# A change to a kernel

A Trainium2 kernel in Tile. Each change is traced through the code before it is run; then its result is given, and at the end why.

## The inputs

From the reference program:

~~~python
D_MODEL = 1024
BATCH = 1
SEQ = 2048
DEPTH = 1
CHUNK = 64
EPS = 1e-6
HEAD_DV = 64
MIX_W = D_MODEL
RET_W = MIX_W // 4
GLA_W = MIX_W // 4
HG_W = MIX_W - RET_W - GLA_W
RET_HEADS = RET_W // HEAD_DV
HG_HEADS = HG_W // HEAD_DV
GLA_HEADS = GLA_W // HEAD_DV
RET_DK = 64
HG_DK = 64
GLA_DK = HEAD_DV // 2
RET_KW = RET_HEADS * RET_DK
HG_FD = HG_HEADS * HG_DK
GLA_KW = GLA_HEADS * GLA_DK
GLA_RANK = 16
GLA_GATE_NORM = 16.0
ROPE_BASE = 10000.0
D_FF = 256 * ((8 * D_MODEL // 3 + 255) // 256)
CONV_W = 3
IN_SIZES = (RET_KW, RET_KW, RET_W, RET_W,
            HG_FD, HG_FD, HG_W, HG_W,
            GLA_KW, GLA_KW, GLA_W, GLA_W, GLA_RANK)
N_IN = sum(IN_SIZES)
kernel_name = "hybrid_ret_hgrn2_gla_convffn_adaln"
_drawn_inputs = setup_inputs
def setup_inputs(seed: int = 0) -> dict:
    key = jax.random.key(seed)
    ks = jax.random.split(key, 15)
    f32 = jnp.float32
    def nrm(k, shape, s):
        return jax.random.normal(k, shape, f32) * s
    return {
        "x": nrm(ks[0], (BATCH, SEQ, D_MODEL), 1.0),
        "c": nrm(ks[1], (BATCH, D_MODEL), 1.0),
        "w_in": nrm(ks[2], (DEPTH, D_MODEL, N_IN), D_MODEL ** -0.5),
        "w_gla_up": nrm(ks[3], (DEPTH, GLA_RANK, GLA_KW), GLA_RANK ** -0.5),
        "b_gla": nrm(ks[4], (DEPTH, GLA_KW), 0.01),
        "lb_logits": nrm(ks[5], (DEPTH, HG_FD), 0.5),
        "head_gain": 1.0 + nrm(ks[6], (DEPTH, MIX_W), 0.02),
        "w_out": nrm(ks[7], (DEPTH, MIX_W, D_MODEL), MIX_W ** -0.5),
        "w_ada": nrm(ks[8], (DEPTH, D_MODEL, 6 * D_MODEL), 0.5 * D_MODEL ** -0.5),
        "b_ada": nrm(ks[9], (DEPTH, 6 * D_MODEL), 0.01),
        "w_up": nrm(ks[10], (DEPTH, D_MODEL, 2 * D_FF), D_MODEL ** -0.5),
        "conv_w": nrm(ks[11], (DEPTH, CONV_W, 2 * D_FF), CONV_W ** -0.5),
        "conv_b": nrm(ks[12], (DEPTH, 2 * D_FF), 0.01),
        "w_down": nrm(ks[13], (DEPTH, D_FF, D_MODEL), D_FF ** -0.5),
        "final_gain": 1.0 + nrm(ks[14], (D_MODEL,), 0.02),
    }
def setup_inputs(seed=0):
    import zlib
    import numpy as np
    out = dict(_drawn_inputs(seed))
    spreads = {}
    factors = {'b_gla': 25.135,
     'head_gain': 71.122,
     'b_ada': 4.607,
     'conv_b': 106.994,
     'final_gain': 22.307}
    for name, (base, spread) in spreads.items():
        noise = np.random.default_rng([zlib.crc32(name.encode()), seed]).standard_normal(out[name].shape)
        drawn = base * np.exp(spread * noise) if base else spread * noise
        out[name] = __import__('jax').numpy.asarray(drawn.astype(out[name].dtype))
    for name, factor in factors.items():
        out[name] = (out[name] * factor).astype(out[name].dtype)
    return out
~~~

## The kernel

This version passes the check below. Parts that the changes do not touch are left out, as marked.

~~~python
import heapq
import math
from contextlib import ExitStack
import concourse.bass as bass
import concourse.tile as tile
from concourse import mybir
from concourse._compat import with_exitstack
F32 = mybir.dt.float32
F32R = mybir.dt.float32r
I32 = mybir.dt.int32
U32 = mybir.dt.uint32
AF = mybir.ActivationFunctionType
ALU = mybir.AluOpType
PSUM = bass.MemoryType.PSUM
P = 128
D = 1024
SEQ = 2048
KD = D // P
TB = 512
NB = SEQ // TB
NCH = TB // P
# ... lines 22 to 25 left out
EPS = 1e-6
FCH = [2] * 11
NSB = 2
SB = 2 * TB
ORDER = [("h", 0), ("g", 0), ("h", 1), ("h", 2), ("h", 3), ("r", 0), ("r", 1)]
KTILES = [t for kind, u in ORDER for t in {"h": [2 + u], "g": [6, 7], "r": [u]}[kind]]
V_BADA, V_BGLA, V_LB, V_HG, V_CW, V_CB, V_FG, NV = 0, 48, 49, 53, 61, 193, 237, 245
C_ID, C_CAUS, C_QD, C_KD, C_GC, C_ONE, C_SELH, C_SELG, NC_ = 0, 128, 256, 260, 264, 266, 267, 269, 273
MAGIC = float(0x5F3759DF)
NA4 = 8
NRAW = 2
# ... lines 37 to 43 stand in the diff
FIRST_GAP = 8.0
PAIR_GAP = (5.2, 6.4)
RIDE = (2.4, 7.4, 2), (3.8, 9.0, 2)
STAT_GAP, STAT_LAND, NORM_GAP = 2.4, 3.0, 2.0
class Clock:
    def __init__(self):
        self.t, self.n, self.due, self.line, self.busy = 0.0, 0, [], [], False
        self.riders, self.banks = [], [0.0, 0.0]
    def take(self, hold):
        self.banks = [self.banks[1], self.t + hold]
    def free(self, n):
        return all(t <= self.t for t in self.banks[:n])
    def at(self, us, fn):
        heapq.heappush(self.due, (self.t + us, self.n, fn))
        self.n += 1
    def ride(self, fn, soon, late, n=0):
        ticket = [fn]
        def go():
            if ticket and self.free(n):
                ticket.pop()()
            elif ticket:
                self.riders.append(go)
        def alone():
            if ticket and self.free(n):
                ticket.pop()()
            elif ticket:
                self.at(0.4, alone)
        self.at(soon, lambda: self.riders.append(go))
        self.at(late, alone)
# ... lines 73 to 77 left out
        t, _, fn = heapq.heappop(self.due)
        self.t = max(self.t, t)
        fn()
    def adv(self, us):
        self.t += us
# ... lines 83 to 87 left out
    def chain(self, gen, us):
        def step():
            for gap in gen:
# ... lines 91 to 96 left out
                else:
                    self.at(gap, step)
                    return
        self.line.append((self.t + us, step))
        self._start()
    def _start(self):
        if not self.busy and self.line:
            self.busy = True
            t, step = self.line.pop(0)
            self.at(max(0.0, t - self.t), step)
@with_exitstack
def trunk(ctx, tc, xT, vecs, cvec, cst, rope, msk, wada, win, walow, wgla, wout, wup, wdown, out):
# ... lines 109 to 111 left out
    sb = lambda n, b: ctx.enter_context(tc.tile_pool(name=n, bufs=b))
    ph = sb("h", 1)
    pa = sb("a4", NA4)
# ... lines 115 to 118 left out
    pu = mix.enter_context(tc.tile_pool(name="unit", bufs=2))
    p1 = mix.enter_context(tc.tile_pool(name="const1", bufs=1))
    pp = ctx.enter_context(tc.tile_pool(name="ps", bufs=1, space=PSUM))
# ... lines 122 to 127 left out
    def tiled(out, lhs, rhs, start=True, stop=True, m=32):
        for g in range(0, P, m):
            T.matmul(out[g:g + m], lhs[:, g:g + m], rhs(g) if callable(rhs) else rhs, start=start, stop=stop)
    early_ps = acc_ps
    def late_ps(name, hold=2.0):
        clock.take(hold)
        return pp.tile([P, 512], F32, tag="late", name=name, bufs=2)
# ... lines 135 to 140 left out
    V, S, G, T = nc.vector, nc.scalar, nc.gpsimd, nc.tensor
# ... lines 142 to 146 left out
    causal = c_all[:, C_CAUS:C_CAUS + P]
# ... lines 148 to 154 left out
        for _ in range(3):
# ... lines 156 to 160 left out
    lg = vec[:, V_LB:V_LB + 4]
    e = small("lbe", 4)
    V.tensor_tensor(e[:], lg, lg, op=ALU.subtract)
# ... lines 164 to 169 left out
    c_act = pa.tile([P, D], F32, tag="a4k", name="c_act")
# ... lines 171 to 176 left out
    def ada_load(m, early):
        if early:
            raw = pa.tile([P, D], F32, tag="a4k", name=f"wada{m}")
# ... lines 180 to 183 left out
    def ada(m, raw=None):
# ... lines 185 to 188 left out
        if m == 47:
            held[0] -= 1
    held = [1]
    def room(n):
        while held[0] + n > NA4:
            yield 1.0
        held[0] += n
# ... lines 196 to 207 left out
    def ada_next():
# ... lines 209 to 211 left out
        if m is not None:
            raw = p1.tile([P, D], F32, tag="wada", name=f"wada{m}", bufs=1)
            nc.sync.dma_start(raw[:], wada[m])
            loaded.append((m, raw))
    def piece(src, name, key, both=False, ahead=50, tags=(("whi", 3), ("wlo", 3))):
        ada_next()
        with tc.high_priority(offset=ahead):
            hi, lo = (pw.tile([P, 1024], F32R, tag=t, name=n + name, bufs=bufs) for n, (t, bufs) in zip("hl", tags))
# ... lines 220 to 234 left out
    def split3(ps, lhs, rhs, first, last, more=False):
        T.matmul(ps, lhs[0], rhs[0], start=first, stop=False, skip_group_check=more)
        T.matmul(ps, lhs[0], rhs[1], start=False, stop=False, skip_group_check=more)
        T.matmul(ps, lhs[1], rhs[0], start=False, stop=last, skip_group_check=more)
# ... lines 239 to 245 left out
        ps = acc_ps("ps" + name)
# ... lines 247 to 252 left out
    def tf_gemm(name, i):
        if name in ready:
            return ready.pop(name)
        pss = [acc_ps(f"ps{name}_{j}") for j in range(NCH // 2)]
        for half in range(2):
            hi, lo = piece(win[i + half], f"{name}_{half}", f"i{i + half}")
            for c in range(NCH):
                o = pss[c // 2][:, (c % 2) * 256:(c % 2) * 256 + 256]
                for kk in range(4):
                    k = half * 4 + kk
                    sl = slice(kk * 256, (kk + 1) * 256)
                    cs = slice(c * P, (c + 1) * P)
# ... lines 265 to 269 left out
    def tf512(name, i):
        pss = [acc_ps(f"ps{name}_{c}") for c in range(NCH)]
        for q4 in range(4):
# ... lines 273 to 288 left out
            for c in range(NCH):
                cs = slice(c * P, (c + 1) * P)
# ... lines 291 to 297 left out
    def rstd(acc, name, bc, then, bank=None, gap=4.5):
        bank = bank or late_ps
# ... lines 300 to 342 left out
        for _ in range(n):
            T.matmul(bank[:, 0:256], ident, c_all[:, 0:256], start=True, stop=True, skip_group_check=True)
    def startup():
# ... lines 346 to 357 left out
                t = [pa.tile([P, 1024], F32R, tag="a4k", name=n + name) for n in "hl"]
# ... lines 359 to 367 left out
        def low_sum(name, j):
# ... lines 369 to 372 left out
            T.matmul(ps[:], minus[:], hi[:, sl], start=False, stop=True)
        def low_out(name, j):
            S.copy(W[name][1][:, j * 512:(j + 1) * 512], halves.pop((name, j))[:])
# ... lines 376 to 387 left out
        pc_ = late_ps("ct")
        T.transpose(pc_[:, 0:KD], c_row[:], ident[0:KD, 0:KD])
        cs, cc = small("csig", KD), small("ccol", KD)
        S.activation(cs[:], pc_[:, 0:KD], AF.Sigmoid)
        V.tensor_tensor(cc[:], pc_[:, 0:KD], cs[:], op=ALU.mult)
        cb = [lev_ps(f"cb{j}") for j in range(2)]
        for k in range(KD):
            T.matmul(cb[k // 4][:, (k % 4) * P:(k % 4 + 1) * P], cc[:, k:k + 1].to_broadcast([P, P]), ident, start=True, stop=True)
        minus = pt.tile([P, P], F32R, tag="te", name="minus", bufs=NTE)
        acc = new_acc("n1_0")
        for k in range(KD):
            sumsq(acc, x[k], k, "n1_0_", room=tmp)
        for j in range(2):
            S.copy(c_act[:, j * 512:(j + 1) * 512], cb[j][:])
        S.mul(minus[:], ident, -1.0)
        cond(8)
        ps = late_ps("ssn1_0")
        for c in range(NCH):
            T.matmul(ps[:, c:c + 1], acc[:, c * P:(c + 1) * P], ones, start=True, stop=True)
# ... lines 407 to 412 left out
        ps = late_ps("bcn1_0")
        for c in range(NCH):
            T.matmul(ps[:, c * P:(c + 1) * P], r[:, c:c + 1].to_broadcast([P, P]), ident, start=True, stop=True)
# ... lines 416 to 419 left out
        S.copy(bc[:], ps[:])
        pf, pq = acc_ps("pshfh0_0"), acc_ps("pshqh0_0")
        pv = [acc_ps(f"psvgh0_0_{j}") for j in range(NCH // 2)]
        def put(kind, k, w):
            two = (0, 1) if w == 0 else (0,)
            if kind in "fq":
                sl = slice(k * P, (k + 1) * P)
                for p in two:
                    T.matmul((pf if kind == "f" else pq)[:], W[kind][w][:, sl], h[k][:, p, :],
                             start=k == 0 and w == 0 and p == 0, stop=k == KD - 1 and w == 1, skip_group_check=True)
            else:
                sl = slice((k % 4) * 256, (k % 4 + 1) * 256)
                for c in range(NCH):
                    for p in two:
                        T.matmul(pv[c // 2][:, (c % 2) * 256:(c % 2) * 256 + 256], h[k][:, p, c * P:(c + 1) * P],
# ... lines 435 to 445 left out
        for k, (ld, first, then, wl, wc) in enumerate(plan):
# ... lines 447 to 474 left out
    def norm1_stat(b):
# ... lines 476 to 488 left out
        for k in range(KD + 2):
            clock.at(2.0 * k, lambda k=k: part(k))
# ... lines 491 to 500 left out
    def new_qbd(name, n=64):
        q = p1.tile([P, 2, TB], F32, tag="qbd", name="qb" + name, bufs=3)
        for r0 in range(0, P, n):
            G.memset(q[r0:r0 + n, 1 - r0 // n % 2, :], 0.0)
# ... lines 505 to 507 left out
    kc_ = p1.tile([P, TB], F32, tag="kc", name="kc")
    def tok_tiles(name):
        return (pu.tile([P, NCH, P], F32, tag="v", name="v" + name, bufs=3),
                pu.tile([P, NCH, P], F32, tag="sg", name="sg" + name, bufs=3))
    def tok_evac(vsg, pss):
        v, sg = vsg
        for j, ps in enumerate(pss):
            p3 = ps[:].rearrange("p (c n) -> p c n", n=256)
            c2 = slice(2 * j, 2 * j + 2)
            S.copy(v[:, c2, :], p3[:, :, 0:P])
            S.activation(sg[:, c2, :], p3[:, :, P:256], AF.Sigmoid)
            marked(V.tensor_tensor(sg[:, c2, :], sg[:, c2, :], p3[:, :, P:256], op=ALU.mult))
    def tok_evac4(vsgs, pss, at, first=None):
        for c, ps in enumerate(pss):
            if first:
                first(c, ps)
            for i, (v, sg) in enumerate(vsgs):
                a = at + 256 * i
                gate = ps[:, a + P:a + 256]
                S.copy(v[:, c, :], ps[:, a:a + P])
                S.activation(sg[:, c, :], gate, AF.Sigmoid)
                marked(V.tensor_tensor(sg[:, c, :], sg[:, c, :], gate, op=ALU.mult))
    def post(o, sg, name):
# ... lines 531 to 535 left out
        V.tensor_scalar(ms[:], ms[:], 1.0 / 64, EPS, op0=ALU.mult, op1=ALU.add)
        rs = small("ors" + name)
        newton(ms, rs, 8)
        V.tensor_tensor(o8, o8, rs[:].unsqueeze(2).to_broadcast([P, 8, 64]), op=ALU.mult)
        marked(V.tensor_tensor(o[:], o[:], sg[:], op=ALU.mult))
    def transposed(b, pos, o, name):
        ps = late_ps("oT" + name, 2.4)
        for c in range(NCH):
            T.transpose(ps[:, c * P:(c + 1) * P], o[:, c, :], ident)
        oT = pa.tile([P, 2, TB], F32R, tag="a4k", name="oT" + name)
        g = vec[:, V_HG + pos:V_HG + pos + 1]
        with tc.high_priority(offset=CHAIN):
# ... lines 548 to 554 stand in the diff
            cs = slice(c * 64, c * 64 + 64)
            T.matmul(pss[hh][g:g + 64, cs], lhs, rhs, start=(hh, g) not in begun, stop=True, skip_group_check=True)
            begun.add((hh, g))
        for c in range(NCH):
            for g in (0, 64):
# ... lines 560 to 570 stand in the diff
            S.copy(Sc[:, 0, :], Sst[:])
        for n, u in enumerate(us):
            last = n == len(us) - 1
            dst = Sst[:] if last else Sc[:, n + 1, :]
            if b == 0 and n == 0:
                V.tensor_copy(dst, u)
            elif not last or b < NB - 1:
                V.scalar_tensor_tensor(dst, Sc[:, n, :] if n else Sst[:], decay(n), u, op0=ALU.mult, op1=ALU.add)
        return Sc
    LEVELS = [1, 2, 4, 8, 16, 32]
    EOFF = {2: 0, 4: 256, 8: 384, 16: 448, 32: 480, 64: 496}
    def decays(f, e):
        cur, tree = f[:], []
        for s in LEVELS:
            ev = cur.rearrange("p (n t) -> p n t", t=2)
            tree.append(ev)
            nn = TB // (2 * s)
            cur = e[:, EOFF[2 * s]:EOFF[2 * s] + nn]
            V.tensor_tensor(cur, ev[:, :, 0], ev[:, :, 1], op=ALU.mult)
        return tree, cur
    def gated(name, b, ui, pos, kq, q, decay, subs, qk, sel):
        Sst = states[ui]
        tree, cur = decay
# ... lines 594 to 604 stand in the diff
        nh = 2 * len(subs)
        def faded(li):
            s, ev = LEVELS[li], tree[li]
            nn = TB // (2 * s)
            qv = q[:].rearrange("p h (n t s) -> p h n t s", t=2, s=s)[:, :, :, 1, :]
            kv = kq[:].rearrange("p (n t s) -> p n t s", t=2, s=s)[:, :, 0, :]
            def of_q():
                return V.tensor_tensor(qv, qv, ev[:, :, 0:1].unsqueeze(1).to_broadcast([P, 2, nn, s]), op=ALU.mult)
            def of_k():
                return V.tensor_tensor(kv, kv, ev[:, :, 1:2].to_broadcast([P, nn, s]), op=ALU.mult)
            of_q()
            marked(of_k())
        def ahead(li):
            s = LEVELS[li]
            S.copy(qc[:].rearrange("p h (n s) -> p h n s", s=s),
                   q[:].rearrange("p h (n t s) -> p h n t s", t=2, s=s)[:, :, :, 1, :])
            S.copy(kc_[:], kq[:])
        def level(li, first):
# ... lines 623 to 625 left out
            for c in range(NCH):
                for k0 in [g for g in range(0, P, 32) if g % w < max(s, 32)]:
                    at = c * P + k0 // w * w
                    n, p0 = (c, k0) if s <= 16 else (c // 2, k0 + s * (c % 2))
                    for ps, rs in zip(pss, parts):
                        if first:
                            rhs = qc[rs, :, at // 2:(at + w) // 2].rearrange("p h (n s) -> p h n s", s=s)
                        else:
                            rhs = q[rs, :, at:at + w].rearrange("p h (n t s) -> p h n t s", t=2, s=s)[:, :, :, 1, :]
                        T.matmul(ps[p0:p0 + 32, o + n * w:o + (n + 1) * w].rearrange("p (h n s) -> p h n s", h=2, s=s),
                                 (kc_ if first else kq)[rs, c * P + k0:c * P + k0 + 32], rhs, start=True, stop=True)
        def laid(li, first):
            s = LEVELS[li]
            w = max(32, 2 * s)
            cols = slice(0, 128) if first else slice(128, 256)
            for ps, at, near in zip(pss, attns, nears):
                if s <= 16:
                    mk = m_all[:, 16 * li:16 * li + 16].rearrange("p (n s) -> p n s", s=s)
                    V.copy_predicated(near[:].rearrange("p a (n t s) -> p a n t s", t=2, s=s)[:, :, :, 1, :],
                                      mk.unsqueeze(1).to_broadcast([P, 8, 16 // s, s]),
                                      ps[:, cols].rearrange("p (a n s) -> p a n s", a=8, s=s))
                else:
# ... lines 648 to 659 stand in the diff
        yield FIRST_GAP
        for li in range(0, 6, 2):
            pss = [lev_ps(f"lv{name}_{li}") for _ in parts]
            if li == 0:
                dots = pss[0][:, 256:512]
                for c in range(NCH):
                    tiled(dots[:, c * nh:(c + 1) * nh], qk[:, c * P:(c + 1) * P], sel)
            level(li, True)
            level(li + 1, False)
            with tc.high_priority(offset=CHAIN):
                faded(li + 1)
                if li < 4:
                    ahead(li + 2)
                if li == 0:
                    pairs = dots[:, 0:NCH * nh].rearrange("p (a n) -> p a n", n=len(subs))
                    for i, near in enumerate(nears):
                        V.copy_predicated(near[:], m_all[:, 80:112].unsqueeze(1).to_broadcast([P, 8, 32]),
                                          pairs[:, :, i:i + 1].to_broadcast([P, 8, 32]))
# ... lines 678 to 681 left out
            adv(2 * ML)
            if li:
                clock.pick()
            if li == 4:
                yield None
            yield PAIR_GAP[two]
        ps = lev_ps("kT" + name)
        for c in range(NCH):
            T.transpose(ps[:, c * P:(c + 1) * P], kq[:, c * P:(c + 1) * P], ident)
        kT = pu.tile([P, NCH, P], F32, tag="kT", name="kT" + name, bufs=1)
        with tc.high_priority(offset=CHAIN):
            S.copy(kT[:].rearrange("p c n -> p (c n)"), ps[:])
        adv(MT)
        yield RIDE[0]
        pss = [late_ps(f"u{name}_{n}") for n in range(2)]
        for c in range(NCH):
            m = 32 if two else 64
            for g in range(0, P, m):
                for n, ps in enumerate(pss):
                    rs = slice(64 * n, 64 * n + 64)
                    T.matmul(ps[g:g + m, c * 64:c * 64 + 64], kT[rs, c, g:g + m],
                             subs[g // 32 % len(subs)][1][rs, c, g // 64 * 64:g // 64 * 64 + 64], start=True, stop=True)
        us = pu.tile([P, NCH, 2, 64], F32, tag="us", name="us" + name, bufs=1)
        with tc.high_priority(offset=CHAIN):
            for n, ps in enumerate(pss):
                S.copy(us[:, :, n, :], ps[:, 0:256].rearrange("p (c e) -> p c e", e=64))
            Sc = carry(b, Sst, [us[:, n // 2, n % 2, :] for n in range(8)], lambda n: cur[:, n:n + 1])
        adv(ML)
        yield RIDE[1]
        os = []
        for i, (rows, v, sg) in enumerate(subs):
            if i:
                yield RIDE[1]
# ... lines 715 to 721 stand in the diff
                    S.copy(o[:, :, hh * 64:hh * 64 + 64], ps[:, 0:256].rearrange("p (c e) -> p c e", e=64))
# ... lines 723 to 729 stand in the diff
            while not clock.free(1):
                yield 0.4
            transposed(b, pos + i, o, f"{name}_{i}")
            adv(MT)
    def unit_h(b, u, pos):
        nm = f"h{b}_{u}"
        kq = pu.tile([P, TB], F32, tag="k", name="k" + nm, bufs=3)
        f = pu.tile([P, TB], F32, tag="f", name="f" + nm, bufs=3)
        e = pu.tile([P, TB], F32, tag="e", name="e" + nm)
        ps = cf_gemm("hf" + nm, 4 * u + 1)
        sf, sn = tmp("sf" + nm), tmp("sn" + nm)
# ... lines 741 to 744 left out
        ps = cf_gemm("hq" + nm, 4 * u)
# ... lines 746 to 753 left out
        for hh, (r0, r1) in enumerate(rows):
            S.copy(q[r0:r1, hh, :], sq[r0:r1, :])
        decay = decays(f, e)
        subs = [(rows, *tok_tiles(nm))]
        clock.chain(gated(nm, b, u, pos, kq, q, decay, subs, qk, selh), 7.5 if b == u == 0 else 4.5)
        tok_evac(subs[0][1:], tf_gemm("vg" + nm, 4 * u + 2))
    alow = p1.tile([P, KD, 32], F32R, tag="alow", name="alow")
    gup = p1.tile([32, P], F32, tag="gup", name="gup")
    def gla_weights():
        raw = pt.tile([P, KD, 16], F32, tag="te", name="alraw", bufs=NTE)
        nc.sync.dma_start(raw[:], walow)
        last = [S.copy(alow[:, :, 0:16], raw[:]).ins,
# ... lines 766 to 769 left out
    def unit_g(b, pos):
        nm = f"g{b}"
        kq = pu.tile([P, TB], F32, tag="k", name="k" + nm, bufs=3)
        f = pu.tile([P, TB], F32, tag="f", name="f" + nm, bufs=3)
        e = pu.tile([P, TB], F32, tag="e", name="e" + nm)
        ps = acc_ps("al" + nm)
        for k in range(KD):
            T.matmul(ps[0:32, :], alow[:, k, :], h[k][:, 0, :], start=(k == 0), stop=False)
            T.matmul(ps[0:32, :], alow[:, k, :], h[k][:, 1, :], start=False, stop=(k == KD - 1))
            adv(2 * M512)
        al = tmp("al" + nm, (32, TB))
        S.copy(al[:], ps[0:32, :])
        ps = cf_gemm("ak" + nm, 17)
        S.mul(kq[:], ps[:], 32.0 ** -0.5)
        ps = cf_gemm("aq" + nm, 16)
        qs = tmp("q" + nm)
        S.copy(qs[:], ps[:])
        ps = early_ps("z" + nm)
        T.matmul(ps[:], gup[:], al[:], start=True, stop=True)
        adv(4 * M512)
# ... lines 790 to 800 left out
        subs = []
        q = new_qbd(nm, 32)
        for i in range(2):
            rows = [(32 * i, 32 * i + 32), (64 + 32 * i, 96 + 32 * i)]
            for r0, r1 in rows:
                S.copy(q[r0:r1, i, :], qs[r0:r1, :])
            subs.append((rows, *tok_tiles(f"{nm}_{i}")))
        clock.chain(gated(nm, b, 4, pos, kq, q, decay, subs, qk, selg), 12.5)
        pss = tf512(f"vg{nm}", 18)
        tok_evac4([sub[1:] for sub in subs], pss, 0)
    rots = {}
    def unit_r(b, r, pos):
        nm = f"r{b}_{r}"
        if r == 0:
            rots[b] = pu.tile([P, NCH, 2, 32], F32, tag="rope", name="rope" + nm, bufs=1)
            nc.sync.dma_start(rots[b][:], rope[b])
        cos, sin = (rots[b][:, :, i, :] for i in range(2))
        kk = pu.tile([P, NCH, P], F32, tag="kk", name="kk" + nm)
        kc = pu.tile([P, TB], F32, tag="k", name="kc" + nm, bufs=3)
        q = p1.tile([P, 2, TB], F32, tag="qbd", name="q" + nm, bufs=3)
        vsg = tok_tiles(nm)
        pss = tf512("qkvg" + nm, 22 + 4 * r)
        a, bb = ([tmp(f"{n}{i}{nm}") for i in range(2)] for n in ("ra", "rb"))
        def qk(c, ps):
            for i in range(2):
                S.copy(a[i][:, c * P:(c + 1) * P], ps[:, i * P:(i + 1) * P])
        tok_evac4([vsg], pss, 256, qk)
        s4 = sin.unsqueeze(2).to_broadcast([P, NCH, 2, 32])
        for x, y in zip(a, bb):
# ... lines 830 to 834 left out
            V.tensor_tensor(x8, x8, cos.unsqueeze(2).to_broadcast([P, NCH, 4, 32]), op=ALU.mult)
# ... lines 836 to 838 left out
        V.tensor_tensor(kk[:].rearrange("p c (h n) -> p c h n", n=64),
                        a[1][:].rearrange("p (c h n) -> p c h n", c=NCH, n=64),
                        kd.unsqueeze(1).unsqueeze(3).to_broadcast([P, NCH, 2, 64]), op=ALU.mult)
        clock.chain(retention(nm, b, r, pos, a[0], kk, kc, q, vsg), 14.5 if b < 3 else 11.0)
    def retention(nm, b, r, pos, a, kk, kc, q, vsg):
        v, sg = vsg
        Sst = states[5 + r]
        gc = c_all[:, C_GC + r:C_GC + r + 1]
        qps, kps = lev_ps("qT" + nm), lev_ps("kT" + nm)
        for c in range(NCH):
            T.transpose(qps[:, c * P:(c + 1) * P], a[:, c * P:(c + 1) * P], ident)
        for c in range(NCH):
            T.transpose(kps[:, c * P:(c + 1) * P], kk[:, c, :], ident)
        qn = pu.tile([P, TB], F32, tag="f", name="qn" + nm, bufs=3)
        with tc.high_priority(offset=CHAIN):
            S.copy(kc[:], kps[:])
            S.copy(q[:, 0, :], qps[:])
            S.activation(qn[:], qps[:], AF.Copy, scale=gc)
        ps = late_ps("u" + nm)
        for c in range(NCH):
            tiled(ps[:, c * 64:c * 64 + 64], kk[:, c, :], lambda g: v[:, c, g:g + 64], m=64)
        with tc.high_priority(offset=CHAIN):
            Sc = carry(b, Sst, [ps[:, c * 64:c * 64 + 64] for c in range(NCH)], lambda n: gc)
        adv(2 * MT + ML)
        yield 3.5
        yield from room(1)
        at = pa.tile([P, 8 * P], F32, tag="a4k", name="at" + nm)
        pss = [lev_ps(f"sc{nm}_{hh}") for hh in range(2)]
        for c in range(NCH):
            for ps, r0 in zip(pss, (0, 64)):
                cs = slice(c * P, (c + 1) * P)
                T.matmul(ps[:, cs], kc[r0:r0 + 64, cs], q[r0:r0 + 64, 0, cs], start=True, stop=True)
        with tc.high_priority(offset=CHAIN):
            for hh, ps in enumerate(pss):
                V.tensor_tensor(at[:].rearrange("p (c h n) -> p c h n", c=NCH, h=2)[:, :, hh, :],
                                ps[:].rearrange("p (c n) -> p c n", n=P),
                                causal.unsqueeze(1).to_broadcast([P, NCH, P]), op=ALU.mult)
# ... lines 876 to 882 stand in the diff
            for hh, ps in enumerate(pss):
                S.activation(o[:, :, hh * 64:hh * 64 + 64], ps[:, 0:256].rearrange("p (c e) -> p c e", e=64), AF.Copy,
                             scale=qd[:, hh:hh + 1])
        with tc.high_priority(offset=AFTER):
            post(o, sg, nm)
        held[0] -= 1
        adv(MO)
        yield None
        yield POST_GAP
        yield from room(1)
        while not clock.free(1):
            yield 0.4
        transposed(b, pos, o, nm)
        adv(MT)
# ... lines 897 to 901 left out
    sums = {}
    def new_sums(key):
        n = f"sums{key[0]}{key[1]}"
        sums[key] = pdr.tile([P, 4, 512], F32, tag=n, name=n)
# ... lines 906 to 914 left out
        def add():
            V.tensor_tensor(s1, a21, a22, op=ALU.add)
            V.tensor_tensor(s2, s1, a11, op=ALU.subtract)
# ... lines 918 to 925 left out
    def in_turn(*steps):
# ... lines 927 to 930 left out
        for i, _ in enumerate(steps):
            clock.at(LAND + 2.0 * i, go)
# ... lines 933 to 939 left out
    def out_part(b, half, wp, ps, m, ks):
        ops = oTs[b][4 * half:4 * half + 4]
        for k in ks:
            ws = slice(k * 256 + (m % 2) * P, k * 256 + (m % 2) * P + P)
            split3(ps[:], (wp[0][:, ws], wp[1][:, ws]), (ops[k][:, 0, :], ops[k][:, 1, :]), k == 0, k == 3, True)
            adv(3 * M512)
    def out_begin(b, half, i):
        wp = out_piece(b, half, i)
        pss = [acc_ps(f"y{b}_{half}_{m}") for m in (2 * i, 2 * i + 1)]
        for m, ps in zip((2 * i, 2 * i + 1), pss):
            out_part(b, half, wp, ps, m, range(3))
        return wp, pss
    def out_half(b, half, acc=None, after_pieces=None, begun=(), own=None):
        all_done()
        for i in range(4):
            wp, pss = begun[i] if i < len(begun) else (out_piece(b, half, i), None)
            if i == 3 and after_pieces:
                after_pieces()
            for m in (2 * i, 2 * i + 1):
# ... lines 959 to 961 left out
                ps = pss[m % 2] if pss else acc_ps(f"y{b}_{half}_{m}")
                out_part(b, half, wp, ps, m, range(3, 4) if pss else range(4))
                with tc.high_priority(offset=HOT):
                    marked(V.scalar_tensor_tensor(x1[m], ps[:], G1[:, m:m + 1], x1[m], op0=ALU.mult, op1=ALU.add))
                if half == 1:
                    with tc.high_priority(offset=HOT):
                        sumsq(acc, x1[m], m, f"n2_{b}_", room=own)
        held[0] -= 4
    put_off = []
    def out_finish(b, after_pieces=None, begun=(), own=None):
# ... lines 972 to 983 left out
        def then():
# ... lines 985 to 989 left out
            for m in range(KD):
                clock.at(NORM_GAP * m, lambda m=m: part(m))
        clock.at(6.0, rstd(acc, f"n2_{b}", bc[:], then if b else lambda: put_off.append(then), gap=8.0 if b < NB - 1 else 10.0))
# ... lines 993 to 996 left out
    def hc_tile(name):
        pool, tag, bufs, whole = hc_room.pop(0)
        if whole:
# ... lines 1000 to 1004 left out
        tag, bufs = take("w4", W4)
        return pw.tile([P, 1024], F32R, tag=tag, name=name, bufs=bufs)
    R_H, R_HC, R_A4 = [(ph, "h", 8, True)] * 8, [(None, "hc", 8, True)] * 8, [(pa, "a4k", NA4, True)] * NA4
# ... lines 1008 to 1010 left out
    def split(src, hi, lo):
        S.copy(hi, src)
        marked(V.tensor_tensor(lo, src, hi, op=ALU.subtract))
# ... lines 1014 to 1025 left out
    def product(ps, A, B, i, first):
        for k in range(4):
            sl = slice(k * P, (k + 1) * P)
            split3(ps[:], (A[i][0][:, sl], A[i][1][:, sl]), B[i, k],
                   first and k == 0, k == 3, not first)
            adv(3 * M512)
# ... lines 1032 to 1066 left out
    PE, DVE, ACT, SP = (getattr(mybir.EngineType, n) for n in ("PE", "DVE", "Activation", "SP"))
    ctx.enter_context(tc.manual_schedule(engines={PE}))
    with tc.manual_schedule(engines={DVE, ACT, SP}):
# ... lines 1070 to 1073 left out
        for g in range(4):
            rs = slice(32 * g, 32 * g + 32)
# ... lines 1076 to 1127 left out
    for i, ps in zip((1, 2), begun):
# ... lines 1129 to 1188 left out
        nm = f"{s}_{f}"
# ... lines 1190 to 1229 left out
        nm = f"{s}_{f}"
# ... lines 1231 to 1256 left out
    def up_first(s, f, A, B, before, begun=None):
        nm = f"{s}_{f}"
# ... lines 1259 to 1292 left out
        before = None
# ... lines 1294 to 1317 left out
    def down_norm(s, h, y, acc, bc, bank=None):
        b = 2 * s + h
        order = [6, 7, 0, 1, 2, 3, 4, 5] if h == 0 else range(KD)
        def scale(m):
            V.scalar_tensor_tensor(y[h, m], y[h, m], vec2[:, V_FG - V_CW + m:V_FG - V_CW + m + 1], bc[:], op0=ALU.mult, op1=ALU.mult)
            G.dma_start(out[b, :, m, :], y[h, m])
            if m == order[-1]:
                done.add(("n3", b))
        def then():
            for i, m in enumerate(order):
                clock.at(2.0 * i, lambda m=m: scale(m))
        clock.at(7.0 if h else 10.0, rstd(acc, f"n3_{b}", bc[:], then, bank=bank, gap=10.5))
    def last_operands(s):
        r = []
        for k in range(NF // 2):
            nm = f"{s}_3_{k}"
            with tc.high_priority(offset=60):
                ra = raw_half(sums["d", k][:, BLOCK[3], :], "rd" + nm)
                at = pa.tile([P, 1024], F32R, tag="a4k", name="dA" + nm) if k < 8 else w4_tile("dA" + nm)
                A = split(ra, at[:, 0:512], at[:, 512:1024])
# ... lines 1338 to 1341 left out
                r.append((A, split(rb[:], bt[:, 0, :], bt[:, 1, :])))
        return r
    def last_product(s, y, acc):
        ops = last_operands(s)
        n = TB // 2
        def run(banks, ps, cols, cost):
            for k, (A, B) in enumerate(ops):
                for p, bank in zip(ps, banks):
                    sl = slice(p * P, (p + 1) * P)
                    split3(bank, [a[:, sl] for a in A], [x[:, cols] for x in B], k == 0, k == len(ops) - 1)
                    adv(3 * cost)
        def add(bank, p, cols, last=False):
            with tc.high_priority(offset=HOT):
                V.scalar_tensor_tensor(y[1, p][:, cols], bank, G2[:, p:p + 1], y[1, p][:, cols], op0=ALU.mult,
                                       op1=ALU.add)
                if not last:
                    sumsq(acc, y[1, p], p, f"n3_{s}_1_", sl=cols, first=False)
                    return
                sq = late(f"sqn3_{s}_1_{p}")
                S.activation(sq[:, cols], y[1, p][:, cols], AF.Square)
                return sq
        def sums_of(p, t, src, first):
            for c in range(2):
                T.matmul(p[:, c:c + 1], src[:, t * n + c * P:t * n + (c + 1) * P], ones, start=first and c == 0,
                         stop=not first and c == 1, skip_group_check=True)
        def norm(t, p, sq, banks):
            cols = slice(t * n, (t + 1) * n)
            def first():
# ... lines 1370 to 1376 left out
                clock.at(4.0, lambda: second(r))
# ... lines 1378 to 1385 left out
            def second(r):
                bc = banks(f"bcn3_{s}_1_{t}")
                for c in range(2):
                    T.matmul(bc[:, c * P:(c + 1) * P], r[:, c:c + 1].to_broadcast([P, P]), ident, start=True, stop=True)
                for m in range(KD):
                    clock.at(0.6 * m, lambda m=m: scale(m, bc))
            return first
        whole = slice(0, TB)
        banks = [acc_ps(f"dL{p}") for p in range(2)]
        run([b[:] for b in banks], (0, 1), whole, M512)
        for p, b in enumerate(banks):
            add(b[:], p, whole)
        for t, (one, bank) in enumerate(((late_ps, lev_ps), (acc_ps, late_ps))):
            cols = slice(t * n, (t + 1) * n)
            banks = [one(f"dL{t}_{p}") for p in range(2)]
            run([banks[0][:, 0:n]], (2,), cols, M256)
            add(banks[0][:, 0:n], 2, cols)
            p = bank(f"ssn3_{s}_1_{t}")
            clock.at(2.6, lambda p=p, t=t: sums_of(p, t, acc, True))
            run([banks[1][:, 0:n]], (3,), cols, M256)
            clock.at(2.0, norm(t, p, add(banks[1][:, 0:n], 3, cols, True), bank))
    def down_stage(s, between):
        X = [acc_ps(f"dX{s}_{p}") for p in range(4)]
        y = None
        accs = [px.tile([P, TB], F32, tag=t, name=f"n3a{s}_{h}", bufs=1) for h, t in enumerate(("ssacc", "bc2"))]
        for i in TURN:
# ... lines 1412 to 1417 left out
            elif i in (2, 5):
                ps = [f(f"dY{s}_{i}_{p}") for p, f in enumerate((lev_ps, lev_ps, late_ps, late_ps))]
            for k in range(NF // 2):
                nm = f"{s}_{i}_{k}"
                with tc.high_priority(offset=60):
# ... lines 1423 to 1426 left out
                    at = w4_tile("dA" + nm)
                    hi, lo = split(ra, at[:, 0:512], at[:, 512:1024])
# ... lines 1429 to 1432 left out
                for p in range(4):
                    sl = slice(p * P, (p + 1) * P)
                    split3(ps[p][:], (hi[:, sl], lo[:, sl]), B, k == 0 and i in (1, 2, 5, 3), k == NF // 2 - 1,
                           i in (6, 7, 4))
                    adv(3 * M512)
# ... lines 1438 to 1440 left out
            with tc.high_priority(offset=HOT):
# ... lines 1442 to 1445 left out
                if i in WHOLE:
                    h, m = INTO[i][-1]
                    for p in range(4):
                        sumsq(accs[h], y[h, m + p], m + p, f"n3_{s}_{h}_", first=i in (2, 5) and p == 0, room=t2k if i == 3 else None)
# ... lines 1450 to 1476 left out
    for _ in ahead:
        pass
    up_inputs_rest(B)
    up_stage(1, A, B)
    down_stage(1, None)
    clock.until(lambda: {("n3", NB - 2), ("n3", NB - 1)} <= done)
def _constants(np):
    c = np.zeros((P, NC_), np.float32)
    c[:, C_ID:C_ID + P] = np.eye(P)
    j, i = np.arange(P)[:, None], np.arange(P)[None, :]
    c[:, C_CAUS:C_CAUS + P] = i >= j
    inv = (10000.0 ** (-np.arange(0, 64, 2, dtype=np.float32) / np.float32(64))).astype(np.float32)
    ang = (np.arange(SEQ, dtype=np.float32)[:, None] * inv[None, :]).astype(np.float32)
    tab = lambda t: t.astype(np.float32).reshape(NB, NCH, P, 32).transpose(0, 2, 1, 3)
    rope = np.stack([tab(np.cos(ang)), tab(np.sin(ang))], 3)
    lg = np.log1p(-(2.0 ** (-5.0 - np.arange(4))))
    t = np.arange(P)[:, None]
    c[:, C_QD:C_QD + 4] = np.exp(lg[None, :] * (t + 1))
    c[:, C_KD:C_KD + 4] = np.exp(-lg[None, :] * (t + 1)) * 64.0 ** -0.5
    gc = np.exp(lg * P)
    for r in range(2):
        c[:64, C_GC + r] = gc[2 * r]
        c[64:, C_GC + r] = gc[2 * r + 1]
    c[:, C_ONE] = 1.0
    c[:64, C_SELH] = 1.0
    c[64:, C_SELH + 1] = 1.0
    for n, r0 in enumerate((0, 64, 32, 96)):
        c[r0:r0 + 32, C_SELG + n] = 1.0
    m = np.zeros((P, 7, 64), np.uint32)
    for li in range(7):
        s = 1 << li
        for r in range(64):
            blk = (r // s) * 2 * s
            m[blk:blk + s, li, r] = 1
    return c, rope, m.reshape(P, 448)
def _pack(np, a):
    f = np.float32
    w = a["w_in"][0]
    off = np.cumsum([0, 256, 256, 256, 256, 512, 512, 512, 512, 128, 128, 256, 256, 16])
    rq, rk, rv, rg, hq, hf, hi, hg, aq, ak, av, ag, al = (w[:, off[i]:off[i + 1]] for i in range(13))
    perm = np.concatenate([np.arange(32) + 32 * n for n in (0, 2, 1, 3)])
    cf = lambda m: m.reshape(KD, P, P).transpose(1, 0, 2).reshape(P, 1024)
    def tf(x, y):
        m = np.concatenate([x, y], 1).reshape(2, 4, P, 256).transpose(0, 2, 1, 3)
# ... lines 1521 to 1537 left out
    for n in FCH:
        w_ = 8 // n * P
        blk = wd[f0:f0 + n].reshape(n, P, D // w_, w_).transpose(2, 1, 0, 3)
        wdown.append(blk.reshape(n, P, 1024))
        f0 += n
    col = lambda v: v.reshape(-1, P).T
    cw = a["conv_w"][0].reshape(3, 2 * NF, P).transpose(2, 1, 0).reshape(P, 6 * NF)
    vecs = np.concatenate([
        col(a["b_ada"][0]), a["b_gla"][0][perm][:, None], col(a["lb_logits"][0]),
        col(a["head_gain"][0])[:, KTILES], cw, col(a["conv_b"][0]), col(a["final_gain"])], 1)
    cst, rope, msk = _constants(np)
    r = {
        "xT": a["x"][0].reshape(NB, TB, KD, P).transpose(0, 3, 2, 1),
        "vecs": vecs, "cvec": a["c"], "cst": cst, "rope": rope, "msk": msk,
        "wada": a["w_ada"][0].T.reshape(48, P, D),
        "win": np.stack(win), "walow": walow, "wgla": a["w_gla_up"][0][:, perm],
        "wout": wout, "wup": wup, "wdown": np.concatenate(wdown),
    }
    return {k: np.ascontiguousarray(v) for k, v in r.items()}
# ... lines 1557 to 1565 left out
def kernel(**inputs):
    import numpy as np
    from concourse.bass_utils import run_bass_kernel_spmd
    arrays = _pack(np, {k: np.asarray(v) for k, v in inputs.items()})
# ... lines 1570 to 1572 left out
    return np.ascontiguousarray(o.transpose(0, 3, 2, 1)).reshape(1, SEQ, D)
~~~

## The check

Each version is built for the chip and then run in the instruction-level simulator with its race detector on. The run must end, and the outputs must be finite and agree with the reference within bounds. A version can fail by a data race, a semaphore race, a deadlock, NaN or inf, wrong values, a read of memory that it has not written, or a refusal by the build. The simulator fills memory that was never written with NaN and refuses most reads of bytes that still belong to an earlier tile. Tile gives a tile its slot at its first write; tiles of one tag take their slots in the order in which the code first writes them, while other ready work may be reordered; a deadlock over slots is found when the kernel is built.

## Change 1, to the kernel above

~~~diff
--- before.py
+++ after.py
@@ -37,7 +37,7 @@
 HOT = 600
 CHAIN = 400
 AFTER = 200
-M512, M256, MF, ML, MT, MO, MS = 0.227, 0.12, 0.224, 0.5, 0.44, 1.6, 0.85
+M512, M256, MF, ML, MT, MO, MS = 0.227, 0.12, 0.224, 0.5, 0.44, 1.2, 0.85
 LEVEL_GAP = (3.2, 4.2)
 POST_GAP = 21.0
 LAND = 7.5
@@ -548,7 +548,7 @@
             S.activation(oT[:, 0, :], ps[:], AF.Copy, scale=g)
             V.scalar_tensor_tensor(oT[:, 1, :], ps[:], g, oT[:, 0, :], op0=ALU.mult, op1=ALU.subtract)
         oTs[b][pos] = oT
-    def attn_out(name, b, attn, v, ql, Sc, chunk):
+    def attn_out(name, b, attn, v, ql, Sc, chunk, keys):
         pss = [late_ps(f"o{name}_{hh}", 2.8) for hh in range(2)]
         begun = set()
         def add(hh, g, c, lhs, rhs):
@@ -560,11 +560,15 @@
                 for hh in range(2) if b or chunk(c, g) else ():
                     add(hh, g, c, ql(hh)[:, c * P + g:c * P + g + 64], Sc[hh * 64:hh * 64 + 64, chunk(c, g), :])
         for c in range(NCH):
-            for hh, (at, col) in enumerate(attn):
-                for g in (0, 64):
-                    k0 = (c * 2 + col) * P + g
-                    add(hh, g, c, at[:, k0:k0 + 64], v[:, c, hh * 64:hh * 64 + 64])
+            for g in (0, 64):
+                for hh, (at, col) in enumerate(attn):
+                    rs, lhs = keys(at, 2 * c + col, g)
+                    add(hh, g, c, lhs, v[rs, c, hh * 64:hh * 64 + 64])
         return pss
+    def own_keys(at, n, g):
+        return slice(g, g + 64), at[g:g + 64, n, :]
+    def all_keys(at, n, g):
+        return slice(0, P), at[:, n * P + g:n * P + g + 64]
     def carry(b, Sst, us, decay):
         Sc = pu.tile([P, 8, 64], F32, tag="Sc", name="Sc", bufs=2)
         if b:
@@ -594,11 +598,11 @@
         two = len(subs) > 1
         parts = [slice(0, 64), slice(64, P)] if two else [slice(0, P)]
         attns, nears = [], []
-        yield from room(len(subs))
+        yield from room(1)
+        whole = pa.tile([P, len(subs), 8, 64], F32, tag="a4k", name=f"at{name}")
+        G.memset(whole[:], 0.0)
         for i, _ in enumerate(subs):
-            at = pa.tile([P, 8 * P], F32, tag="a4k", name=f"at{name}_{i}")
-            G.memset(at[:], 0.0)
-            attns.append(at)
+            attns.append(whole[:, i])
             near = pu.tile([P, 8, 32], F32, tag="rope" if i else "near", name=f"near{name}_{i}", bufs=1)
             G.memset(near[:], 0.0)
             nears.append(near)
@@ -648,12 +652,11 @@
                     for r0 in range(0, P, w):
                         for odd in range(2):
                             p0 = r0 + s * odd
-                            S.copy(at[r0:r0 + s, :].rearrange("p (c o h n) -> p c o h n", c=2, o=2, h=2)[:, :, odd, :, r0 + s:r0 + w],
+                            S.copy(at[r0:r0 + s].rearrange("p (c o h) n -> p c o h n", c=2, o=2)[:, :, odd, :, s:w],
                                    ps[p0:p0 + s, cols].rearrange("p (c h n) -> p c h n", c=2, h=2))
                 if s == 16:
                     for r0 in range(0, P, 32):
-                        S.copy(at[r0:r0 + 32, :].rearrange("p (a n) -> p a n", a=8)[:, :, r0:r0 + 32],
-                               near[r0:r0 + 32])
+                        S.copy(at[r0:r0 + 32, :, r0 % 64:r0 % 64 + 32], near[r0:r0 + 32])
         with tc.high_priority(offset=CHAIN):
             ahead(0)
             faded(0)
@@ -715,7 +718,7 @@
             o = pu.tile([P, NCH, P], F32, tag="o", name=f"o{name}_{i}", bufs=3)
             heads = [(at, i) for at in attns] if two else [(attns[0], hh) for hh in range(2)]
             pss = attn_out(f"{name}_{i}", b, heads, v, lambda hh: q[hh * 64:hh * 64 + 64, i if two else hh, :], Sc,
-                           lambda c, g: 2 * c + g // 64)
+                           lambda c, g: 2 * c + g // 64, own_keys)
             adv(MO)
             with tc.high_priority(offset=CHAIN):
                 for hh, ps in enumerate(pss):
@@ -723,7 +726,7 @@
             with tc.high_priority(offset=AFTER):
                 post(o, sg, f"{name}_{i}")
             os.append(o)
-        held[0] -= len(subs)
+        held[0] -= 1
         for i, o in enumerate(os):
             yield POST_GAP if i == 0 else 3.0
             yield from room(1)
@@ -876,7 +879,7 @@
         adv(MS)
         yield 3.0
         pss = attn_out(nm, b, [(at, hh) for hh in range(2)], v, lambda hh: qn[hh * 64:hh * 64 + 64, :], Sc,
-                       lambda c, g: c)
+                       lambda c, g: c, all_keys)
         o = pu.tile([P, NCH, P], F32, tag="o", name="o" + nm, bufs=3)
         qd = c_all[:, C_QD + 2 * r:C_QD + 2 * r + 2]
         with tc.high_priority(offset=CHAIN):
~~~

### Trace

1. Inventory in diff order.
   - `MO` goes from 1.6 to 1.2. It is a clock estimate, and the clock decides when later steps are traced.
   - `attn_out` gains `keys`, its loop order becomes c, g, hh, and the operands come from `keys`. It writes two `late` PSUM banks.
   - `own_keys` and `all_keys` are new.
   - `gated` makes one `a4k` tile `whole` `[P, len(subs), 8, 64]` in place of one tile per sub. `room(len(subs))` becomes `room(1)`.
   - `laid` has new destinations for s=32 and for the copies out of `near`.
   - `gated` passes `own_keys` and releases 1 from `held`. `retention` passes `all_keys`.

2. Does `whole` fit its slot? Two subs take 2·8·64·4 = 4096 bytes and one takes 2048. The old tile took 8·128·4 = 4096, so the tag does not grow. One tile is allocated, `room(1)` adds one to `held` and `held[0] -= 1` returns it. The oT tiles still take their own `room(1)`. The counts balance.

3. Who writes all of `whole` before a read? `G.memset(whole[:], 0.0)` covers both subs. `attns.append(whole[:, i])` gives `[P, 8, 64]` views of the same tile, so tracking stays on that tile. No unwritten bytes remain.

4. The `near` copies run at r0 = 0, 32, 64, 96. Destination columns are `r0 % 64` to +32, so 0, 32, 0, 32. The source is `[32, 8, 32]` and the destination `[32, 8, 32]`. Row 96 formerly used query columns 96..127, which are columns 32..63 of its own 64-block. These agree.

5. The s=32 copies have w = 64 and r0 = 0 and 64. For r0=64, odd=1, p0 = 96. The source is `[32, 2, 2, 32]`. The destination `at[64:96]` viewed as c, o, h at o=1 with columns 32..63 has the same shape. The old columns were 96..127, the same queries. Block index c·4+o·2+h equals the old (2c+o)·2+h. Correct.

6. Does dropping the other 64 keys change the values? In the old tile, s=32 wrote only r0+32..r0+64 and `near` only 32-blocks, so every entry linking different 64-blocks was zero. `own_keys` for g=64 reads `at[64:128, n, :]` with `v[64:128, c, ...]`: 64 rows on both operands, and the output is `pss[hh][64:128]`. Partition starts match and the sum is equal. `all_keys` gives `n*P+g` with n=2c+col, equal to the old `k0`. For two subs `enumerate(attn)` still gives hh the row half and col the sub. Values hold.

7. Start flags: `begun` holds (hh, g) pairs, and each first matmul clears two quadrants of its bank. At b=0 the (0,0) state product is skipped, so c=1, g=0 starts that region. The later c=0 product finds clear bits and overwrites. Changing the order of g and hh keeps one start per pair. This closes by the per-quadrant rule in the Trainium skill's PSUM page.

8. Which rows of the array feed each bank? State products use `ql(hh)`, partitions hh·64..hh·64+63. Bank 0 is therefore fed by row tile 0 and bank 1 by row tile 64. Formerly the products that followed had K=128 and occupied every row, so no other row tile could run beside them. Now the contraction is 64 rows at g, for every hh.

9. Run the end of the state loop and the first attention trip, as (rows, out partitions, bank):
   - State c=3: (0, 0, b0), (64, 0, b1), (0, 64, b0), (64, 64, b1).
   - Attention c=0: (0, 0, b0), (0, 0, b1), (64, 64, b0), (64, 64, b1).
   - In bank 1, partitions 0..63 are written by rows 64..127 and then, four matmuls later, by rows 0..63. In bank 0, partitions 64..127 go from rows 0 to rows 64, also four later.
   - c=1 to c=3 repeat the attention row, so each bank then alternates row tiles 0 and 64, on different quadrants.

10. Is there a wait between those writes? `T.matmul` calls follow on one engine. Tile gives two TensorE instructions queue order only, which does not suffice across row tiles. The Trainium skill's PSUM page says different row tiles may not access one bank at the same time, that software must synchronize them, and that such writes into one bank and quadrant raised a collision. Nothing in `attn_out` stands between the state loop and the attention loop.

11. Does timing or quadrant separation close it? The alternation in the attention loop lands on different quadrants, and neighbours use different banks. The handover pairs share bank and quadrant. (0, 0, b1) queues behind (0, 0, b0) on the same sub-array, so (64, 0, b1), issued earlier and of equal length, has probably ended. The Trainium skill's TensorE page reports matmuls starting and ending in program order across row tiles. It is still not an ordering by semaphore.

12. Elsewhere in the kernel, the u products give `ps` n the rows 64n, `level` gives each part its own `ps`, and `retention` gives r0 = 0 and 64 separate banks. One bank per row tile is kept there. `attn_out` for gated units now departs from it in every block and unit, from `h0_0` on.

13. Forecast: slots, zeros, shapes, flags and values close. The deciding place is the two `late` banks, now written from row tiles 0 and 64 with queue order alone, including the same bytes at the handover. A detector applying the row-tile rule would report unordered PSUM writes at the first gated unit. If it accepts program order on the tensor queue, nothing else found would stop the run.

Verdict before the run: it fails with a data race (chance of passing: 45 in 100).

### Result

The version failed with a data race.

~~~text
PsumBankConflict: PSUM bank conflict (core 0): PE WRITE(oh0_0_0_1_1455) and the earlier PE WRITE(oh0_0_0_1_1455) both use PSUM bank 0, partitions 0-31, and nothing orders them: the earlier instruction is PE instruction #655 and engine PE is only synchronized with PE instructions through #543. PSUM collision: two Tensor Engine matmuls from different row tiles (stationary operands at SBUF partitions 64 and 0, tiling mode 64x64) write the same PSUM bank quadrant (partitions 0-63 and 0-63) without ordering. The PE array runs different row tiles of one tiling mode concurrently; on trn2 this is NRT error 1004 (PSUM_COLLISION) at 4 or more fp32 columns per matmul and silently wrong sums at 1-2 columns.
Prior Instruction I-1467 :  PE Matmult out=[dt.float32@oh0_0_0_1_1455_set+192:[[512, 64], [1, 64]]] in=[dt.float32@Sc_1317_set+33152:[[512, 64], [1, 64]], dt.float32@qbh0_0_722_set+66432:[[1024, 64], [1, 64]]] start_tensor_calc=False stop_tensor_calc=True tile_size=(64, 64) tile_position=(64, 0) 
Current Instruction I-1471 :  PE Matmult out=[dt.float32@oh0_0_0_1_1455_set:[[512, 64], [1, 64]]] in=[dt.float32@vh0_0_734_set+64:[[512, 64], [1, 64]], dt.float32@ath0_0_791_set+64:[[512, 64], [1, 64]]] start_tensor_calc=False stop_tensor_calc=True tile_size=(64, 64) tile_position=(0, 0) 
~~~

## Trying a fix

Steps 9 and 10 found it. I-1467 is the c=3 state product from row tile 64; I-1471 is the c=0 attention product from row tile 0. Both write partitions 0-63 of `oh0_0_0_1`. The repair must give each row tile its own bank and add the parts afterwards.

~~~diff
--- before.py
+++ after.py
@@ -552,17 +552,18 @@
         pss = [late_ps(f"o{name}_{hh}", 2.8) for hh in range(2)]
         begun = set()
-        def add(hh, g, c, lhs, rhs):
-            cs = slice(c * 64, c * 64 + 64)
-            T.matmul(pss[hh][g:g + 64, cs], lhs, rhs, start=(hh, g) not in begun, stop=True, skip_group_check=True)
-            begun.add((hh, g))
+        own = keys is own_keys
+        def add(bank, hh, g, c, lhs, rhs):
+            c0 = (256 * hh if own else 0) + c * 64
+            T.matmul(pss[bank][g:g + 64, c0:c0 + 64], lhs, rhs, start=(bank, g) not in begun, stop=True, skip_group_check=True)
+            begun.add((bank, g))
         for c in range(NCH):
             for g in (0, 64):
                 for hh in range(2) if b or chunk(c, g) else ():
-                    add(hh, g, c, ql(hh)[:, c * P + g:c * P + g + 64], Sc[hh * 64:hh * 64 + 64, chunk(c, g), :])
+                    add(hh, hh, g, c, ql(hh)[:, c * P + g:c * P + g + 64], Sc[hh * 64:hh * 64 + 64, chunk(c, g), :])
         for c in range(NCH):
             for g in (0, 64):
                 for hh, (at, col) in enumerate(attn):
                     rs, lhs = keys(at, 2 * c + col, g)
-                    add(hh, g, c, lhs, v[rs, c, hh * 64:hh * 64 + 64])
+                    add(g // 64 if own else hh, hh, g, c, lhs, v[rs, c, hh * 64:hh * 64 + 64])
         return pss
     def own_keys(at, n, g):
@@ -722,6 +723,12 @@
             adv(MO)
             with tc.high_priority(offset=CHAIN):
-                for hh, ps in enumerate(pss):
-                    S.copy(o[:, :, hh * 64:hh * 64 + 64], ps[:, 0:256].rearrange("p (c e) -> p c e", e=64))
+                for g, ps in zip((0, 64), pss):
+                    S.copy(o[g:g + 64, :, :].rearrange("p c (h e) -> p h c e", h=2),
+                           ps[g:g + 64, :].rearrange("p (h c e) -> p h c e", h=2, e=64))
+                for hh, g in ((0, 64), (1, 0)):
+                    c0 = 0 if b or g else 1
+                    oh = o[g:g + 64, c0:NCH, hh * 64:hh * 64 + 64]
+                    V.tensor_tensor(oh, oh, pss[hh][g:g + 64, hh * 256 + c0 * 64:hh * 256 + 256].rearrange("p (c e) -> p c e", e=64),
+                                    op=ALU.add)
             with tc.high_priority(offset=AFTER):
                 post(o, sg, f"{name}_{i}")
~~~

For gated units, rows 64t now write only bank t, with 256 columns per `hh`, so no bank sees two row tiles. Two banks still suffice. The copies take the attention products, and the adds bring in the state products that lie in the other bank, skipping the unwritten chunk 0 at b=0. Retention keeps its layout. The new risks are a four-dimensional copy pattern, the start flags over 512 columns, and a later fault that the conflict hid; all look moderate. Chance of passing: 86 in 100.

The patched version passed the check.

The run passed, so the conflict is gone and the layout by row tile gives right values. The patch cures the fault: the two row tiles no longer share a bank. The word "must" before the patch is too strong, since a wait for the completion of the earlier row tile's writes would also order them. It keeps the single `whole` tile and the 64-row contraction. It gives up accumulating every state product in PSUM, since half of them are now added by `V.tensor_tensor`. The patched version was not run on a chip. No other printed place needs mending.

## Why change 1 failed

The deciding rule stands in the message, and the Trainium skill's PSUM page agrees: two row tiles of one tiling mode may not write one bank and quadrant without ordering, and queue order on the tensor engine is not such an ordering. Before the change, the attention products contracted over 128 rows. Only the state products were 64-row tiles, and each bank took them from one row tile.

On a chip the skill page gives error 1004 for overlapping writes at four or more columns, and these have 64. Whether this pair, four matmuls apart, really overlaps is not run.

The trace in hindsight. Steps 8 to 10 decided it, and they hold. Step 13's "the same bytes at the handover" is false of the handover pairs of steps 9 and 11. The state product of c=3 writes columns 192 to 255 and the attention product of c=0 writes columns 0 to 63, so each pair shares the bank and its quadrants but no bytes. The same bytes are written by the state and attention products of one c, which are sixteen matmuls apart. The conflict does not need shared bytes. Step 11's "has probably ended" is a guess about timing; the result settles only that the checker accepts neither program order nor spacing for row tiles, not what a chip does. Step 13 left that choice open, and the message closes it. The first run stopped at the conflict, before the values of the new layout were tested. The patched version keeps the slot, the zeros, the `near` and s=32 destinations and the key slices of steps 2 to 6, and it passed, which bears those steps out together. For gated units, step 7's start flags were recast per bank and g, so they were not run there as the trace describes them. No second fault showed.

To carry over. When a change shortens a matmul's contraction to a partition slice, list for each PSUM bank and quadrant the start partitions of all operands that feed it. If two different row tiles of one tiling mode write the same one, queue order on the tensor engine does not order them.
